# A change to a kernel

A Trainium2 kernel in Tile for eight cores. Each change is traced through the code before it is run; then its result is given, and at the end why.

## The inputs

From the reference program:

~~~python
D_MODEL = 1024
BATCH = 1
SEQ = 1024
DEPTH = 2
CHUNK = 64
N_META = 16
N_MIXERS = 2
EPS = 1e-6
GLA_HEADS = 4
GLA_KEY = D_MODEL // 2
GLA_DK = GLA_KEY // GLA_HEADS
GLA_DV = D_MODEL // GLA_HEADS
GLA_GATE_RANK = 16
GLA_TAU = 16.0
GLA_IN = 2 * GLA_KEY + 2 * D_MODEL
ATT_HEADS = 8
ATT_HEAD_DIM = D_MODEL // ATT_HEADS
KV_LATENT = 256
IDX_HEADS = 8
IDX_DIM = 64
TOPK_MAX = 256
Q_BLOCK = 128
DSA_IN = ATT_HEADS * ATT_HEAD_DIM + KV_LATENT + IDX_HEADS * IDX_DIM + IDX_DIM + IDX_HEADS
REL_BUCKETS = 32
REL_MAX_DIST = 128
D_FF = -(-(8 * D_MODEL) // (3 * 256)) * 256
N_GLA = (DEPTH + 1) // 2
N_DSA = DEPTH // 2
kernel_name = "hybrid_gla_dsa_streaming_trunk"
_drawn_inputs = setup_float32
def setup_float32(seed: int = 0) -> dict:
    key = jax.random.key(0)
    ks = jax.random.split(key, 20)
    nrm = lambda k, shape, fan_in: jax.random.normal(k, shape, jnp.float32) * fan_in ** -0.5
    gain = lambda k, shape: 1.0 + 0.05 * jax.random.normal(k, shape, jnp.float32)
    return {
        "x": jax.random.normal(ks[0], (BATCH, SEQ, D_MODEL), jnp.float32),
        "meta": jax.random.normal(ks[1], (N_META, D_MODEL), jnp.float32),
        "norm_mix": gain(ks[2], (DEPTH, D_MODEL)),
        "norm_ffn": gain(ks[3], (DEPTH, D_MODEL)),
        "norm_final": gain(ks[4], (D_MODEL,)),
        "gla_w_in": nrm(ks[5], (N_GLA, D_MODEL, GLA_IN), D_MODEL),
        "gla_w_a1": nrm(ks[6], (N_GLA, D_MODEL, GLA_GATE_RANK), D_MODEL),
        "gla_w_a2": nrm(ks[7], (N_GLA, GLA_GATE_RANK, GLA_KEY), GLA_GATE_RANK),
        "gla_b_a": 0.1 * jax.random.normal(ks[8], (N_GLA, GLA_KEY), jnp.float32),
        "gla_g_out": gain(ks[9], (N_GLA, D_MODEL)),
        "gla_w_out": nrm(ks[10], (N_GLA, D_MODEL, D_MODEL), D_MODEL),
        "dsa_w_in": nrm(ks[11], (N_DSA, D_MODEL, DSA_IN), D_MODEL),
        "dsa_g_kv": gain(ks[12], (N_DSA, KV_LATENT)),
        "dsa_w_uk": nrm(ks[13], (N_DSA, ATT_HEADS, KV_LATENT, ATT_HEAD_DIM), KV_LATENT),
        "dsa_w_uv": nrm(ks[14], (N_DSA, ATT_HEADS, KV_LATENT, ATT_HEAD_DIM), KV_LATENT),
        "dsa_w_out": nrm(ks[15], (N_DSA, ATT_HEADS * ATT_HEAD_DIM, D_MODEL), ATT_HEADS * ATT_HEAD_DIM),
        "rel_bias": 0.5 * jax.random.normal(ks[16], (REL_BUCKETS, ATT_HEADS), jnp.float32),
        "ffn_w_in": nrm(ks[17], (DEPTH, D_MODEL, 2 * D_FF), D_MODEL),
        "ffn_w_out": nrm(ks[18], (DEPTH, D_FF, D_MODEL), D_FF),
    }
def setup_float32(seed=0):
    import zlib
    import numpy as np
    out = dict(_drawn_inputs(seed))
    spreads = {}
    factors = {'dsa_g_kv': 6.639}
    for name, (base, spread) in spreads.items():
        noise = np.random.default_rng([zlib.crc32(name.encode()), seed]).standard_normal(out[name].shape)
        drawn = base * np.exp(spread * noise) if base else spread * noise
        out[name] = __import__('jax').numpy.asarray(drawn.astype(out[name].dtype))
    for name, factor in factors.items():
        out[name] = (out[name] * factor).astype(out[name].dtype)
    return out
def setup_inputs():
    return {k: jnp.asarray(v).astype(jnp.bfloat16) for k, v in setup_float32(0).items()}
~~~

## The kernel

This version passes the check below. Parts that the changes do not touch are left out, as marked.

~~~python
import ml_dtypes
import numpy as np
import concourse.bass as bass
import concourse.tile as tile
from concourse import mybir
from concourse.replica_groups import get_cc_xor_peer_info
F32 = mybir.dt.float32
F32R = mybir.dt.float32r
BF = mybir.dt.bfloat16
F16 = mybir.dt.float16
AF = mybir.ActivationFunctionType
ALU = mybir.AluOpType
AX = mybir.AxisListType
D = 1024
# ... lines 15 to 17 left out
BIG = 1.0e18
# ... lines 19 to 55 left out
def kernel(tc, ins, outs):
    nc = tc.nc
    V, S, G, T, Y = nc.vector, nc.scalar, nc.gpsimd, nc.tensor, nc.sync
# ... lines 59 to 66 left out
    vhd = V.partition_id() // 2
    gpid = G.partition_id()
# ... lines 69 to 71 left out
    with contextlib.ExitStack() as top:
# ... lines 73 to 75 left out
        dram = top.enter_context(tc.tile_pool(name="dram", bufs=1, space=bass.MemoryType.DRAM))
# ... lines 77 to 81 left out
        def refine(pool, y, m, shape, tg):
            t = pool.tile(shape, F32, name="nt" + tg)
            V.tensor_tensor(t[:], y, y, ALU.mult)
            V.scalar_tensor_tensor(t[:], t[:], -0.5, m, ALU.mult, ALU.mult)
            V.scalar_tensor_tensor(y, t[:], 1.5, y, ALU.add, ALU.mult)
# ... lines 87 to 89 left out
        qch, is_a, is_b = percore[:, 0:1], percore[:, 1:2], percore[:, 2:3]
        identb = ctile([128, 128], BF, "identb")
        identh = ctile([128, 128], F16, "identh")
# ... lines 93 to 101 left out
        for i in range(8):
            G.memset(io8[:, i : i + 1], 255.0 - i)
        hT = wk.tile([128, 8, 2, 66], F32, name="hT")
        with contextlib.ExitStack() as st:
# ... lines 106 to 110 left out
            for t in range(4):
                Y.dma_start(out=xr[:, t, :], in_=x[0, bass.ds(half * 512 + t * 128, 128), :])
# ... lines 113 to 118 left out
            G.dma_start(out=gv2[0:16, :], in_=ins["norm_ffn"].rearrange("a (k p) -> (a k) p", p=128))
            G.dma_start(out=gv2[16:18, :], in_=ins["dsa_g_kv"].rearrange("a (k p) -> (a k) p", p=128))
            G.dma_start(out=gv2[18:20, :], in_=ins["gla_g_out"].rearrange("a (k p) -> (a k) p", p=128))
            w3 = ins["gla_w_in"][0].rearrange("(k p) c -> p k c", p=128)
            wkv = pa.tile([128, 8, 400], BF, name="wkv")
            for b in range(2):
                sl = slice(4 * b, 4 * b + 4)
                Y.dma_start(out=wkv[:, sl, 0:128], in_=w3[:, sl, bass.ds(hd * 128 + 512, 128)])
                Y.dma_start(out=wkv[:, sl, 128:384], in_=w3[:, sl, bass.ds(hd * 256 + 1024, 256)])
# ... lines 128 to 132 left out
            G.dma_start(out=wa2[0:16, :], in_=ins["gla_w_a2"][0])
            G.dma_start(out=wa2[16:17, :], in_=ins["gla_b_a"][:, :])
# ... lines 135 to 138 left out
            G.dma_start(out=rb[:], in_=ins["rel_bias"][:, :])
            G.dma_start(out=ohs[:], in_=oh_d[:, :])
            wq = pa.tile([128, 8, 128], BF, name="wq")
            wr = pa.tile([128, 8, 256], BF, name="wr")
            Y.dma_start(out=wq[:], in_=w3[:, :, bass.ds(hd * 128, 128)])
            Y.dma_start(out=percore[:], in_=per_d[bass.ds(pid, 1), :, :].rearrange("a p c -> (a p) c"))
            Y.dma_start(out=wr[:], in_=w3[:, :, bass.ds(hd * 256 + 2048, 256)])
            xo = pa.tile([128, D], BF, name="xo")
            mo = pa.tile([2, D], BF, name="mo")
            Y.dma_start(out=xo[0:64, :], in_=x[0, bass.ds(pid * 64, 64), :])
            Y.dma_start(out=xo[64:128, :], in_=x[0, bass.ds(pid * 64 + 512, 64), :])
            Y.dma_start(out=mo[:], in_=meta[bass.ds(pid * 2, 2), :])
# ... lines 151 to 153 left out
            V.tensor_copy(identh[:], ident)
# ... lines 155 to 164 left out
            V.tensor_copy(pick[:, 0:1], pick[:, bass.ds(vhd * 2, 1)])
# ... lines 166 to 202 left out
            def square(t):
                n, src = (128, xr[:, t, :]) if t < 4 else (16, mr[:])
                junk = pa2.tile([128, D], F32, name="junk", tag="junk")
                S.activation(junk[0:n, :], src, AF.Square, accum_out=ss[0:n, t : t + 1])
            for ko in range(8):
                tp = ps.tile([128, 528], BF, name="tp", **(dict(tag=f"kv{ko % 4}") if ko % 4 > 1 else dict(tag="a", bufs=2)))
# ... lines 209 to 213 left out
                S.activation(hh[:, ko, :], tp[:], AF.Copy, scale=gT[:, ko : ko + 1])
                V.scalar_tensor_tensor(hl[:, ko, :], tp[:], gT[:, ko : ko + 1], hh[:, ko, :], ALU.mult, ALU.subtract)
# ... lines 216 to 229 left out
            V.tensor_scalar(ms[:], ss[:], 1.0 / D, EPS, ALU.mult, ALU.add)
            S.activation(rs[:], ms[:], AF.Ln)
            S.activation(rs[:], rs[:], AF.Exp, scale=-0.5)
# ... lines 233 to 254 left out
            def v_rows(t):
                S.activation(vsb[:, t, :], kvp[t][:, 128:384], AF.Copy, scale=rs2[:, t : t + 1])
# ... lines 257 to 273 left out
            V.tensor_reduce(msum[0:16, 0, :], mmp[0:16, 0].rearrange("p a w -> p w a"), AX.X, ALU.add)
# ... lines 275 to 280 left out
            for b in range(2):
                V.tensor_scalar(na[:, H[b]], zp[:, H[b]], 0.0, None, ALU.max)
                V.scalar_tensor_tensor(na[:, H[b]], zp[:, H[b]], 0.0, na[:, H[b]], ALU.min, ALU.subtract)
                S.activation(na[:, H[b]], na[:, H[b]], AF.Exp)
# ... lines 285 to 291 left out
            for b in range(2):
                S.activation(na[:, H[b]], na[:, H[b]], AF.Ln, bias=1.0)
            V.tensor_scalar(nm[:], zm[:], 0.0, None, ALU.max)
            V.scalar_tensor_tensor(nm[:], zm[:], 0.0, nm[:], ALU.min, ALU.subtract)
            for b in range(2):
                V.scalar_tensor_tensor(gsb[:, H[b]], zp[:, H[b]], 0.0, na[:, H[b]], ALU.min, ALU.subtract)
            S.activation(nm[:], nm[:], AF.Exp)
            S.activation(nm[:], nm[:], AF.Ln, bias=1.0)
            V.scalar_tensor_tensor(gm[:], zm[:], 0.0, nm[:], ALU.min, ALU.subtract)
# ... lines 301 to 307 left out
            for b in range(2):
                q_mm(b)
                T.matmul(rcp[:, H[b]], umat, gsb[:, H[b]], start=True, stop=True)
                S.activation(
                    ee[:, 2 * b : 2 * b + 2, :].rearrange("p a b -> p (a b)"), rcp[:, H[b]], AF.Exp, scale=1.0 / 16.0
# ... lines 313 to 327 left out
            V.tensor_reduce(msum[:, 1:7, :], mmp[:, 1:7].rearrange("p s a w -> p s w a"), AX.X, ALU.add)
# ... lines 329 to 333 left out
            S.activation(dec[:], totp[:], AF.Exp, scale=1.0 / 16.0)
# ... lines 335 to 338 left out
            smeta = pa.tile([128, 256], F32, name="smeta")
# ... lines 340 to 342 left out
            for c in range(8):
# ... lines 344 to 346 left out
                if c == 0:
                    V.tensor_copy(loc[:, 0, :], kvo)
                    G.tensor_copy(cum[:, 0:1], dec[:, 0:1])
                else:
                    V.scalar_tensor_tensor(state[c], state[c - 1], dec[:, c : c + 1], kvo, ALU.mult, ALU.add)
                    G.tensor_tensor(cum[:, c : c + 1], cum[:, c - 1 : c], dec[:, c : c + 1], ALU.mult)
                if c in (1, 3, 5):
                    q_mm(3 + c // 2)
                if c == 1:
                    rcm = ps.tile([128, 16], F32, name="rcm", tag="a", bufs=2)
                    T.matmul(rcm[:], gm[:], umat[0:16, 0:16], start=True, stop=True)
                    S.activation(kdm[:], rcm[:], AF.Exp, scale=1.0 / 16.0)
# ... lines 359 to 364 left out
                if c == 5:
                    smp = ps.tile([128, 256], F32, name="smp", tag="a", bufs=2)
                    T.matmul(smp[:], mrow[:, 0:128], mrow[:, 128:384], start=True, stop=True)
                    S.copy(smeta[:], smp[:])
            for ko in (6, 7):
                q_mm(ko)
            G.tensor_copy(sfin[:, 256:257], cum[:, 7:8])
            sall = pa.tile([128, 8, 257], F32, name="sall")
            with tc.collective(replica_groups=GROUPS, shared_outs=[sall[:]], sems=1) as cc:
                inc = cc.remote_dma_broadcast_einops(sall[:], sfin[:], remote_sem=cc.sems[0], repeat="R p f -> S p R f")
                cc.wait_inc(cc.sems[0], inc, acquire=[sall[:]])
# ... lines 376 to 384 left out
                o = ps.tile([128, 256], F32, name="rp", tag="m", bufs=2)
                for ko in range(8):
                    for src in (hh, hl):
                        T.matmul(
                            o[:],
                            src[:, ko, t * 128 : (t + 1) * 128],
                            wr[:, ko, :],
                            start=ko == 0 and src is hh,
                            stop=ko == 7 and src is hl,
                        )
                return o
            def r_gate(t, o):
                S.activation(srg[:, t, :], o[:], AF.Silu, scale=rs[:, t : t + 1])
            def residual(k2):
                tp = ps.tile([128, 2, 132], BF, name="tpo", tag="a", bufs=2)
                for k in range(2):
                    ko = 2 * k2 + k
                    T.transpose(tp[:, k, 0:128], xo[:, ko * 128 : (ko + 1) * 128], identb[:])
                    T.transpose(tp[:, k, 128:130], mo[:, ko * 128 : (ko + 1) * 128], identb[0:2, 0:2])
                S.copy(hT[:, 2 * k2 : 2 * k2 + 2, :, 0:64], tp[:, :, 0:128].rearrange("p k (a b) -> p k a b", a=2))
                for a in range(2):
                    V.tensor_copy(hT[:, 2 * k2 : 2 * k2 + 2, a, 64:66], tp[:, :, 128:130])
            rp0 = r_mm(0)
            comb = pa.tile([128, 8, 2, 2, 66], F16, name="comb")
            omp = ps.tile([128, 2, 16], F32, name="omp", tag="a", bufs=2)
            for e in range(2):
                T.matmul(omp[:, e, :], smeta[:, e * 128 : (e + 1) * 128], qm[:], start=True, stop=True)
            omr = pa.tile([128, 2, 16], F32, name="omr")
            omq = pa.tile([128, 2, 16], F32, name="omq")
# ... lines 414 to 419 stand in the diff
                T.matmul(
                    op[c // 2][p0 : p0 + 64, :],
                    qT[:, c * 64 : (c + 1) * 64],
                    state[c],
                    start=True,
                    stop=False,
                    skip_group_check=True,
                )
                if c == 3:
                    osp = ps.tile([128, 16], F32, name="osp", tag="a", bufs=2)
                    for e in range(2):
                        T.matmul(osp[:], onesf[:], omq[:, e, :], start=e == 0, stop=e == 1)
                    mm = pa.tile([128, 16], F32, name="mm")
                    my = pa.tile([128, 1, 16], F32, name="my")
                    V.tensor_scalar(mm[:], osp[:], 1.0 / 256.0, EPS, ALU.mult, ALU.add)
                    S.activation(my[:, 0, :], mm[:], AF.Ln)
# ... lines 436 to 447 stand in the diff
            oy = pa.tile([128, 4], F32, name="oy")
            ot = pa.tile([128, 4], F32, name="ot")
            ojk = pa.tile([128, 256], F32, name="ojk")
            for t in range(4):
                T.matmul(
                    op[t][:], qc[:, t * 128 : (t + 1) * 128], sin[:], start=False, stop=True, skip_group_check=True
                )
                S.activation(ojk[:], op[t][:], AF.Square, accum_out=oss[:, t : t + 1])
            gps2 = ps.tile([128, 20], BF, name="gps2", tag="a", bufs=2)
            T.transpose(gps2[:], gv2[:], identb[0:20, 0:20])
            V.tensor_copy(gT[:, 16:36], gps2[:])
            V.tensor_tensor(om[:], oss[:], rs2n[:, 0:4], ALU.mult)
            S.activation(oy[:], om[:], AF.Ln, bias=epsc[:, 0:1])
            S.activation(oy[:], oy[:], AF.Exp, scale=-0.5)
            act_set("silu_and_others")
            V.tensor_scalar(om[:], om[:], EPS, None, ALU.add)
            V.tensor_tensor(ot[:], oy[:], oy[:], ALU.mult)
            V.tensor_tensor(oy[:], oy[:], rs[:, 0:4], ALU.mult)
            V.scalar_tensor_tensor(ot[:], ot[:], -0.5, om[:], ALU.mult, ALU.mult)
            V.scalar_tensor_tensor(oy[:], ot[:], 1.5, oy[:], ALU.add, ALU.mult)
            def head_gate(t):
                f = pa2.tile([128, 256], F32, name="ogf", tag="ogf", bufs=4)
                V.scalar_tensor_tensor(f[:], op[t][:], oy[:, t : t + 1], srg[:, t, :], ALU.mult, ALU.mult)
                return f
            def flip(t, f):
                tpc = []
                for e in range(2):
                    o = ps.tile([128, 128], F32, name="tpc", **(dict(tag="a", bufs=2) if e else dict(tag=f"kv{t}")))
                    T.transpose(o[:], f[:, e * 128 : (e + 1) * 128], ident)
                    tpc.append(o[:].rearrange("p (s w) -> p s w", w=64))
                for e in range(2):
                    S.activation(comb[:, 2 * t : 2 * t + 2, 0, e, 0:64], tpc[e], AF.Copy, scale=gT[:, 34 + e : 35 + e])
                for e in range(2):
                    hi, lo = [comb[:, 2 * t : 2 * t + 2, a, e, 0:64] for a in range(2)]
                    V.scalar_tensor_tensor(lo, tpc[e], gT[:, 34 + e : 35 + e], hi, ALU.mult, ALU.subtract)
# ... lines 483 to 496 left out
            for e in range(2):
# ... lines 498 to 501 left out
                V.scalar_tensor_tensor(lo, src, g, hi, ALU.mult, ALU.subtract)
# ... lines 503 to 508 left out
            for c in range(5):
                tb = ps.tile([8, 416], F32, name="tb", **(dict(tag="m", bufs=2) if c < 2 else dict(tag=f"kv{c - 2}")))
# ... lines 511 to 515 left out
            G.dma_start(out=tabd[:], in_=tabs[:])
            ogr = wk.tile([128, 8, 264], F16, name="ogr", tag="oh")
# ... lines 518 to 533 left out
        kc = pw2.tile([128, 1040], F32, name="kc")
        bias = pw1.tile([128, 8, 1040], BF, name="bias")
        ukT = pw1.tile([128, 8, 2, 128], BF, name="ukT")
        def load_dsa():
            for r in range(2):
                Y.dma_start(out=wkd[:, :, r * 64 : r * 64 + 64], in_=src[:, :, 1792:1856])
            Y.dma_start(out=wd[:, :, 1280:1864], in_=src[:, :, 1280:1864])
            Y.dma_start(out=wd[:, :, 0:1280], in_=src[:, :, 0:1280])
            Y.dma_start(out=uk[:], in_=ins["dsa_w_uk"][0].rearrange("h (e p) d -> p h e d", p=128))
            Y.dma_start(out=uv[:], in_=ins["dsa_w_uv"][0].rearrange("h (e p) d -> p h e d", p=128))
            Y.dma_start(out=kc[:], in_=kc_d[0:1, :].to_broadcast([128, 1040]))
        def acc_banks(ps, nm):
            t = [ps.tile([128, 512], F32, name=f"{nm}{b}", tag=f"acc{b}") for b in range(3)]
            return t, [
                t[b][:, 0 : n * 132].rearrange("p (a w) -> p a w", a=n) for b, n in enumerate((3, 3, 2))
            ]
        pbc = contextlib.ExitStack()
        psbc = pbc.enter_context(tc.psum_pool(name="psBC", bufs=1))
        accBt, accB = acc_banks(psbc, "accB")
        rv = ogr[:].rearrange("p r (a e w) -> p r a e w", a=2, e=2)
        for m in range(8):
            o = accBt[m // 3][:, (m % 3) * 132 : (m % 3) * 132 + 132]
            for kk in range(8):
                for a in range(2):
                    T.matmul(
                        o,
                        wgo[:, kk, m * 128 : (m + 1) * 128],
                        rv[:, 2 * (kk // 2) : 2 * (kk // 2) + 2, a, kk % 2, :],
                        start=kk == 0 and a == 0,
# ... lines 563 to 569 stand in the diff
            for b, (k0, k1) in enumerate(((0, 3), (3, 6), (6, 8))):
                n = k1 - k0
                if add is not None:
                    V.tensor_tensor(src[:, k0:k1, :], src[:, k0:k1, :], add[b], ALU.add)
                S.activation(sq[:, k0:k1, :], src[:, k0:k1, :], AF.Square)
                G.tensor_tensor(
                    hg[:, k0:k1, :],
                    src[:, k0:k1, :],
                    gT[:, gcol + k0 : gcol + k1].unsqueeze(2).to_broadcast([128, n, ntok]),
                    ALU.mult,
                )
                for k in range(k0, k1):
                    T.matmul(sp[:], onesr[:], sq[:, k, :], start=k == 0, stop=k == 7)
            y = pool.tile([128, ntok], F32, name="y" + tg)
            m = pool.tile([128, ntok], F32, name="m" + tg)
            S.activation(y[:], sp[:], AF.Ln, bias=epsc[:, 0:1], scale=1.0 / D)
            S.activation(y[:], y[:], AF.Exp, scale=-0.5)
            if precise:
                V.tensor_scalar(m[:], sp[:], 1.0 / D, EPS, ALU.mult, ALU.add)
                refine(pool, y[:], m[:], [128, ntok], tg)
            yb = y[:].unsqueeze(1).to_broadcast([128, 2, ntok])
            for k2 in range(4):
                sl = slice(2 * k2, 2 * k2 + 2)
                if precise:
                    V.tensor_tensor(hg[:, sl, :], hg[:, sl, :], yb, ALU.mult)
                    S.copy(hi_out[:, sl, :], hg[:, sl, :])
                    G.tensor_tensor(lo_out[:, sl, :], hg[:, sl, :], hi_out[:, sl, :], ALU.subtract)
# ... lines 597 to 603 stand in the diff
            for b, (k0, k1) in enumerate(((0, 3), (3, 6), (6, 8))):
                n = k1 - k0
                V.tensor_tensor(src[:, k0:k1, :], src[:, k0:k1, :], add[b], ALU.add)
                V.tensor_tensor(
                    hg[:, k0:k1, :],
                    src[:, k0:k1, :],
                    gT[:, gcol + k0 : gcol + k1].unsqueeze(2).to_broadcast([128, n, 132]),
                    ALU.mult,
                )
                S.copy(hi[:, k0:k1, :], hg[:, k0:k1, :])
                S.activation(sq[:, k0:k1, :], src[:, k0:k1, :], AF.Square)
                (G if b < 2 else V).tensor_tensor(lo[:, k0:k1, :], hg[:, k0:k1, :], hi[:, k0:k1, :], ALU.subtract)
            for k in range(8):
                T.matmul(sp[:], onesr[:], sq[:, k, :], start=k == 0, stop=k == 7)
            y = pool.tile([128, 132], F32, name="y" + tg)
            m = pool.tile([128, 132], F32, name="m" + tg)
            S.activation(y[:], sp[:], AF.Ln, bias=epsc[:, 0:1], scale=1.0 / D)
            S.activation(y[:], y[:], AF.Exp, scale=-0.5)
            V.tensor_scalar(m[:], sp[:], 1.0 / D, EPS, ALU.mult, ALU.add)
            refine(pool, y[:], m[:], [128, 132], tg)
            return y, hg
        def ffn_load(i, j, pool=ffp):
            w = pool.tile([128, 8, 2, 256], BF, name="fw", tag="fw")
            src = ins["ffn_w_in"][i].rearrange("(k p) c -> p k c", p=128)
            Y.dma_start(out=w[:, :, 0, :], in_=src[:, :, j * 256 : (j + 1) * 256])
            Y.dma_start(out=w[:, :, 1, :], in_=src[:, :, FF + j * 256 : FF + (j + 1) * 256])
            w2 = pool.tile([128, 2, D], BF, name="fw2", tag="fw2")
            Y.dma_start(
                out=w2[:], in_=ins["ffn_w_out"][i, j * 256 : (j + 1) * 256, :].rearrange("(a p) c -> p a c", p=128)
# ... lines 633 to 641 left out
        ) as ps:
            hh = pc.tile([128, 8, 132], BF, name="hhc")
            hl = pc.tile([128, 8, 132], F16, name="hlc")
# ... lines 645 to 648 left out
            def down(j, hi, lo):
                w2 = fl[j][1]
                for a in range(2):
                    for m in range(8):
                        b = m // 3
                        o = accCt[b][:, (m % 3) * 132 : (m % 3) * 132 + 132]
                        for src in (hi, lo):
# ... lines 656 to 663 left out
                            started.add(b)
            def tables():
                for blk in range(2):
                    off = (960 - 512 * blk) - gpid * 64
                    for c0, w, d in ((0, 1024, 16), (1024, 16, 0)):
                        win = tabd[:, bass.ds(off + d, w + 63)]
                        srcb = bass.AP(
                            tensor=win.tensor, offset=win.offset, ap=[[1, 64], [2080, 8], [1, w]]
                        )
                        G.dma_start(out=bias[blk * 64 : blk * 64 + 64, :, c0 : c0 + w], in_=srcb)
# ... lines 674 to 679 left out
            for j in range(11):
# ... lines 681 to 694 left out
                up = pc2.tile([128, 2, 132], F32, name="up", tag="up")
                V.tensor_tensor(sg[:], gu[0][:], yb, ALU.mult)
                S.activation(sg[:], sg[:], AF.Silu)
                V.tensor_tensor(up[:], gu[1][:], yb, ALU.mult)
                V.tensor_tensor(sg[:], sg[:], up[:], ALU.mult)
                ahi = pc2.tile([128, 2, 132], F16, name="ahi", tag="ahi")
                alo = pc2.tile([128, 2, 132], BF, name="alo", tag="alo")
                S.copy(ahi[:], sg[:])
                V.tensor_tensor(alo[:], sg[:], ahi[:], ALU.subtract)
                pend.append((j, ahi, alo))
                if j == 1:
                    tables()
                if len(pend) > 1:
                    down(*pend.pop(0))
            act_set(LNEXP)
            down(*pend.pop(0))
        oT = wk.tile([128, 8, 128], F16, name="oT")
        wdo = cst.tile([128, 8, D], BF, name="wdo", tag="wo")
        Y.dma_start(out=wdo[:], in_=ins["dsa_w_out"][0].rearrange("(k p) c -> p k c", p=128))
        PIECES = ((0, 512, 0, 64), (512, 512, 66, 64), (1024, 16, 64, 2))
        with contextlib.ExitStack() as st:
            pd = st.enter_context(tc.sbuf_pool(name="pd", bufs=1))
            pdr = tc.alloc_tile_pool(name="pdr", bufs=1, side="right")
            hh = pdr.tile([128, 8, 132], BF, name="hhd")
            hl = pdr.tile([128, 8, 132], F16, name="hld")
            hn = pdr.tile([128, 8, 132], F16, name="hnd")
            hv = [t[:].rearrange("p k (a b) -> p k a b", a=2)[:, :, :, 0:64] for t in (hh, hl, hn)]
            kall = pdr.tile([128, 8, 264], F16, name="kall")
# ... lines 723 to 729 stand in the diff
            pjs = contextlib.ExitStack()
            psJ = pjs.enter_context(tc.psum_pool(name="psJ", bufs=1, side="right"))
            qa = pd.tile([128, 4, 128], F16, name="qa")
            qb = pd.tile([128, 4, 128], F16, name="qb")
            def idx_mm(qp, j, i):
                for ko in range(8):
                    T.matmul(
                        qp[:],
                        wd[:, ko, 1280 + j * 128 : 1408 + j * 128],
                        hv[i][:, ko],
                        start=ko == 0 and i == 0,
                        stop=ko == 7 and i == 1,
                    )
            def idx_new():
                return psJ.tile([128, 2, 64], F32, name="qpi", tag="pj", bufs=2)
            def idx_out(j, qp):
                qf = pd.tile([128, 2, 64], F32, name="qf", tag="qf", bufs=2)
                V.tensor_tensor(qf[:], qp[:], y[:].rearrange("p (a b) -> p a b", a=2)[:, :, 0:64], ALU.mult)
                qpf = qf[:].rearrange("p a b -> p (a b)")
                S.copy(qa[0:64, j, :], qpf[0:64, :])
                S.copy(qb[64:128, j, :], qpf[64:128, :])
                V.tensor_tensor(qa[64:128, j, :], qpf[0:64, :], qa[0:64, j, :], ALU.subtract)
                V.tensor_tensor(qb[0:64, j, :], qpf[64:128, :], qb[64:128, j, :], ALU.subtract)
            pdn = contextlib.ExitStack()
            ps = pdn.enter_context(tc.psum_pool(name="psN", bufs=1))
            pdn.enter_context(
                tc.manual_schedule(
                    engines={mybir.EngineType.PE, mybir.EngineType.Activation, mybir.EngineType.DVE}
                )
            )
            wp2 = ps.tile([128, 512], F32, name="wp2")
# ... lines 761 to 768 stand in the diff
            ty = pd.tile([128, 132], F32, name="tyd")
            banks = [(0, 3), (3, 6), (6, 8)]
            for b, (k0, k1) in enumerate(banks):
                V.tensor_tensor(hT2[:, k0:k1, :], hT2[:, k0:k1, :], accC[b], ALU.add)
                S.activation(sq[:, k0:k1, :], hT2[:, k0:k1, :], AF.Square)
                if b == 0:
                    keep_warm(2)
                for k in range(k0, k1):
                    T.matmul(sp[:], onesr[:], sq[:, k, :], start=k == 0, stop=k == 7)
            def hi_part(b):
                k0, k1 = banks[b]
                S.copy(hh[:, k0:k1, :], hg[:, k0:k1, :])
            def lo_part(b, e):
                k0, k1 = banks[b]
                e.tensor_tensor(hl[:, k0:k1, :], hg[:, k0:k1, :], hh[:, k0:k1, :], ALU.subtract)
            for b, (k0, k1) in enumerate(banks):
                gb = gT[:, 8 + k0 : 8 + k1].unsqueeze(2).to_broadcast([128, k1 - k0, 132])
                V.tensor_tensor(hg[:, k0:k1, :], hT2[:, k0:k1, :], gb, ALU.mult)
            for b in range(3):
                hi_part(b)
            S.activation(y[:], sp[:], AF.Ln, bias=epsc[:, 0:1], scale=1.0 / D)
            S.activation(y[:], y[:], AF.Exp, scale=-0.5)
            lo_part(0, G)
            lo_part(1, V)
            lo_part(2, V)
            V.tensor_scalar(my[:], sp[:], 1.0 / D, EPS, ALU.mult, ALU.add)
            V.tensor_tensor(ty[:], y[:], y[:], ALU.mult)
            V.scalar_tensor_tensor(ty[:], ty[:], -0.5, my[:], ALU.mult, ALU.mult)
            V.scalar_tensor_tensor(y[:], ty[:], 1.5, y[:], ALU.add, ALU.mult)
# ... lines 798 to 812 left out
            ks = pd.tile([128, 2, 132], F16, name="ks")
            ky = pd.tile([128, 132], F32, name="ky")
            V.tensor_tensor(ky[:], kp[:], y[:], ALU.mult)
            S.copy(ks[:, 0, :], ky[:])
            V.tensor_tensor(ks[:, 1, :], ky[:], ks[:, 0, :], ALU.subtract)
# ... lines 818 to 822 left out
            for k2 in range(4):
                sl = slice(2 * k2, 2 * k2 + 2)
                V.tensor_tensor(
                    hn[:, sl, :], hg[:, sl, :], y[:].unsqueeze(1).to_broadcast([128, 2, 132]), ALU.mult
# ... lines 827 to 829 left out
            V.tensor_scalar(negm[:], kc[:], qch, -BIG, ALU.is_gt, ALU.mult)
# ... lines 831 to 834 left out
            ):
# ... lines 836 to 851 left out
                ws = pd.tile([128, 8], F32, name="ws")
                V.tensor_scalar(ws[:], wp[:], 8.0**-0.5 * 0.125 * 2.0**-40, None, ALU.mult)
# ... lines 854 to 863 left out
                csq = pd.tile([128, 2, 132], F32R, name="csq")
                S.activation(csq[:], cpz[:], AF.Square)
                def send_latent():
# ... lines 867 to 869 left out
                    cy = pd.tile([128, 132], F32, name="cy")
                    S.activation(cy[:], cps[:], AF.Ln, bias=epsc[:, 0:1], scale=1.0 / 256.0)
                    S.activation(cy[:], cy[:], AF.Exp, scale=-0.5)
                    cs = pd.tile([128, 2, 132], F16, name="cs")
                    for e in range(2):
                        V.scalar_tensor_tensor(
                            cs[:, e, :], cpz[:, e, :], gT[:, 32 + e : 33 + e], cy[:], ALU.mult, ALU.mult
                        )
                    with tc.collective(replica_groups=GROUPS, shared_outs=[call[:]], sems=1) as cc:
                        inc = cc.remote_dma_broadcast_einops(
                            call[:], cs[:].rearrange("p a w -> p (a w)"), remote_sem=cc.sems[0], repeat="R p f -> S p R f"
                        )
                        cc.wait_inc(cc.sems[0], inc, acquire=[call[:]])
                kv5 = kall[:].rearrange("p r (a w) -> p r a w", a=2)
                for h in range(8):
                    spp = ps.tile([128, 1040], F32, name="spp", tag="sc", bufs=2, padded_shape=[128, 1536])
                    j = h // 2
                    for c0, n, w0, ww in PIECES:
                        T.matmul(
                            spp[:, c0 : c0 + n],
                            (qa, qb)[h % 2][:, j, :],
                            kv5[:, :, 0, w0 : w0 + ww],
                            start=True,
                            stop=False,
                        )
                        T.matmul(
                            spp[:, c0 : c0 + n],
                            (qa, qb)[h % 2][:, j, :],
                            kv5[:, :, 1, w0 : w0 + ww],
# ... lines 899 to 930 stand in the diff
                    for ko in range(8):
                        T.matmul(
                            qp[:], wd[:, ko, h * 128 : (h + 1) * 128], hv[2][:, ko], start=ko == 0, stop=ko == 7
                        )
                    S.copy(qs[:, h, :], qp[:].rearrange("p a b -> p (a b)"))
                scale_scores()
                for h in range(8):
                    qp = psJ.tile([128, 2, 128], F32, name="qpl", tag="pj", bufs=2)
                    for e in range(2):
                        T.matmul(qp[:, e, :], ukT[:, h, e, :], qs[:, h, :], start=True, stop=True)
                    S.activation(qlat[:, :, h, :], qp[:], AF.Copy, scale=128.0**-0.5)
                pdr.release()
                pw2.release()
                pl = st.enter_context(tc.sbuf_pool(name="pl", bufs=1, side="right", reuse_waits="tile"))
                lg = pl.tile([128, 8, 1040], F32, name="lg")
                prs = [pl.tile([128, 1152], F16, name=f"pr{i}") for i in range(3)]
                for pr in prs:
                    G.memset(pr[:, 1040:1152], 0.0)
                mid = [pd.tile([128, 3], F32, name=f"mid{i}") for i in range(2)]
                V.memset(mid[0][:, 0:1], 0.125)
                cnts = pd.tile([128, NR], F32, name="cnts")
                cj = pd.tile([128, 1040], F16, name="cj")
                for i in range(NR):
                    m, m2 = mid[i % 2], mid[(i + 1) % 2]
                    step = 0.25 * 0.5 ** (i + 2)
                    last = step if i == NR - 1 else 0.0
                    G.tensor_scalar(m[:, 1:2], m[:, 0:1], last - step, None, ALU.add)
                    G.tensor_scalar(m[:, 2:3], m[:, 0:1], last + step, None, ALU.add)
# ... lines 959 to 968 stand in the diff
                cnt = pd.tile([128, 1], F32, name="cnt")
                V.tensor_scalar(low[:], cnts[:], 0.0, -1.0e6, ALU.is_ge, ALU.mult)
                V.tensor_tensor_reduce(low[:], low[:], cnts[:], 1.0, -255.5, ALU.add, ALU.max, accum_out=cnt[:])
                V.tensor_scalar(cnt[:], cnt[:], 255.5, 248.0, ALU.add, ALU.max)
                eq = pd.tile([128, 8], F32, name="eq")
# ... lines 974 to 980 stand in the diff
                        for e in range(2):
                            T.matmul(
                                lp[:, c0 : c0 + n],
                                qlat[:, e, h, :],
                                cv5[:, :, e, w0 : w0 + ww],
                                start=e == 0,
                                stop=False,
                            )
                        T.matmul(lp[:, c0 : c0 + n], jb[:], bias[:, h, c0 : c0 + n], start=False, stop=True)
                    S.copy(lg[:, h, :], lp[:])
                cmeta = pd.tile([128, 2, 16], F16, name="cmeta")
                for e in range(2):
                    G.tensor_copy(cmeta[:, e, :].rearrange("p (r w) -> p r w", r=8), cv5[:, :, e, 64:66])
                for b in range(3):
                    kts = range(4 * b, min(4 * b + 4, 9))
                    n = 128 if b < 2 else 16
                    tpc = psJ.tile([128, 4, 2, 128], F16, name="tpk", tag="pj", bufs=2)
                    for e in range(2):
                        if b == 2:
                            T.transpose(tpc[0:16, 0, e, :], cmeta[:, e, :], identh[:])
                            continue
                        for r in range(8):
                            p0 = (r % 2) * 64
                            T.transpose(
                                tpc[p0 : p0 + 64, r // 2, e, :], cv5[:, r, e, 66 * b : 66 * b + 64], identh[:]
                            )
                    S.copy(crow[0:n, 4 * b : 4 * b + len(kts)], tpc[0:n, 0 : len(kts)])
            pjs.close()
            with tc.psum_pool(name="psE", bufs=2) as ps, tc.sbuf_pool(name="pe2", bufs=2) as pe2, tc.manual_schedule(
# ... lines 1010 to 1030 stand in the diff
                    for b in range(3):
                        kts = range(4 * b, min(4 * b + 4, 9))
                        pt = ps.tile([128, 4, 128], F32, name="pt", tag="pt", bufs=6)
                        for kt in kts:
                            T.matmul(
                                pt[:, kt - 4 * b, :], pr[:, kt * 128 : kt * 128 + 128], dg[:], start=True, stop=True
                            )
                        (V.tensor_copy if b == 0 else S.copy)(
                            pts[:, 4 * b : 4 * b + len(kts), :], pt[:, 0 : len(kts), :]
                        )
                    return pts
                def mix(h, pts):
                    up = ps.tile([128, 2, 128], F32, name="upE", tag="up", bufs=1)
                    for e in range(2):
                        for kt in range(9):
                            T.matmul(up[:, e, :], crow[:, kt, e, :], pts[:, kt, :], start=kt == 0, stop=kt == 8)
                    ul = pe2.tile([128, 2, 128], F16, name="ul", tag="ul")
                    S.copy(ul[:], up[:])
                    return ul
                def head(h, ul):
                    ov = ps.tile([128, 128], F32, name="ov", tag="ov", bufs=1)
                    for e in range(2):
                        T.matmul(ov[:], uv[:, h, e, :], ul[:, e, :], start=e == 0, stop=e == 1)
                    V.tensor_copy(oT[:, h, :], ov[:])
                s = [soft(0), soft(1)]
                d = [diag(*s[0])]
                s.append(soft(2))
                tt = turn(0, *d[0])
                d.append(diag(*s[1]))
# ... lines 1060 to 1074 left out
        with contextlib.ExitStack() as st:
# ... lines 1076 to 1080 left out
            for b in range(2):
# ... lines 1082 to 1092 left out
                V.tensor_tensor(
# ... lines 1094 to 1096 left out
                    ALU.add,
                )
            hh = pg.tile([128, 8, 128], F16, name="hhg")
# ... lines 1100 to 1109 left out
            G.memset(oall[:], 0.0)
# ... lines 1111 to 1143 left out
            hg = pg.tile([128, D], F32, name="hgf")
# ... lines 1145 to 1147 left out
            for n in range(2):
# ... lines 1149 to 1153 left out
                V.tensor_tensor(hrow[:, half_n], hrow[:, half_n], acc[n][:], ALU.add)
                S.activation(fsq[:, half_n], hrow[:, half_n], AF.Square, accum_out=fs[:, n : n + 1])
                (V, G)[n].tensor_tensor(hg[:, half_n], hrow[:, half_n], gnf[:, half_n], ALU.mult)
            fm = pg.tile([128, 1], F32, name="fm")
            fy = pg.tile([128, 1], F32, name="fy")
            V.tensor_tensor(fm[:], fs[:, 0:1], fs[:, 1:2], ALU.add)
            S.activation(fy[:], fm[:], AF.Ln, bias=epsc[:, 0:1], scale=1.0 / D)
            S.activation(fy[:], fy[:], AF.Exp, scale=-0.5)
            ob = pg.tile([128, D], BF, name="ob")
            S.activation(ob[:, 0:320], hg[:, 0:320], AF.Copy, scale=fy[:, 0:1])
            V.tensor_scalar(ob[:, 320:D], hg[:, 320:D], fy[:], None, ALU.mult)
# ... lines 1165 to 1196 left out
~~~

## The check

Each version is built for the chip and then run in the instruction-level simulator with its race detector on. The run must end, and the outputs must be finite and agree with the reference within bounds. A version can fail by a data race, a semaphore race, a deadlock, NaN or inf, wrong values, a read of memory that it has not written, or a refusal by the build. The simulator fills memory that was never written with NaN and refuses most reads of bytes that still belong to an earlier tile. Tile gives a tile its slot at its first write; tiles of one tag take their slots in the order in which the code first writes them, while other ready work may be reordered; a deadlock over slots is found when the kernel is built.

## Change 1, to the kernel above

~~~diff
--- before.py
+++ after.py
@@ -414,6 +414,12 @@
             er = pa.tile([128, 2, 16], F32, name="er")
             V.tensor_copy(omr[:], omp[:])
             V.tensor_tensor(omq[:], omr[:], omr[:], ALU.mult)
+            mine = sall[:, bass.ds(vhd * 2, 1), :].rearrange("p a f -> p (a f)")
+            cb = pa.tile([128, 1], F32, name="cb")
+            sin = pa.tile([128, 256], F32, name="sin")
+            V.scalar_tensor_tensor(cb[:], mine[:, 256:257], is_b, is_a, ALU.mult, ALU.add)
+            V.tensor_scalar(sin[:], smeta[:], cb[:], None, ALU.mult)
+            V.scalar_tensor_tensor(sin[:], mine[:, 0:256], is_b, sin[:], ALU.mult, ALU.add)
             op = [ps.tile([128, 256], F32, name=f"op{t}", tag=f"kv{t}") for t in range(4)]
             for c in range(8):
                 p0 = (c % 2) * 64
@@ -436,12 +442,6 @@
                     S.activation(my[:, 0, :], my[:, 0, :], AF.Exp, scale=-0.5)
                     refine(pa, my[:, 0, :], mm[:], [128, 16], "m")
                     V.tensor_tensor(omr[:], omr[:], my[:].to_broadcast([128, 2, 16]), ALU.mult)
-            mine = sall[:, bass.ds(vhd * 2, 1), :].rearrange("p a f -> p (a f)")
-            cb = pa.tile([128, 1], F32, name="cb")
-            sin = pa.tile([128, 256], F32, name="sin")
-            V.scalar_tensor_tensor(cb[:], mine[:, 256:257], is_b, is_a, ALU.mult, ALU.add)
-            V.tensor_scalar(sin[:], smeta[:], cb[:], None, ALU.mult)
-            V.scalar_tensor_tensor(sin[:], mine[:, 0:256], is_b, sin[:], ALU.mult, ALU.add)
             residual(0)
             oss = pa.tile([128, 4], F32, name="oss")
             om = pa.tile([128, 4], F32, name="om")
@@ -563,7 +563,7 @@
                         stop=kk == 7 and a == 1,
                     )
         def norm_T(pool, ps, ps_tag, src, gcol, ntok, precise, hi_out, lo_out, tg, add=None):
-            big = dict(tag="rl", bufs=3) if tg == "d" else {}
+            big = dict(tag="rl", bufs=5) if tg == "d" else {}
             sq = pool.tile([128, 8, ntok], F32R, name="sq" + tg, **big)
             hg = pool.tile([128, 8, ntok], F32, name="hg" + tg, **big)
             sp = ps.tile([128, ntok], F32, name="sp" + tg, tag=ps_tag, bufs=2 if ps_tag == "pj" else 1)
@@ -597,7 +597,7 @@
                 else:
                     V.tensor_tensor(hi_out[:, sl, :], hg[:, sl, :], yb, ALU.mult)
         def norm_raw(pool, ps, src, add, gcol, hi, lo, tg):
-            big = dict(tag="rl", bufs=3) if tg == "d" else {}
+            big = dict(tag="rl", bufs=5) if tg == "d" else {}
             sq = pool.tile([128, 8, 132], F32R, name="sq" + tg, **big)
             hg = pool.tile([128, 8, 132], F32, name="hg" + tg, **big)
             sp = ps.tile([128, 132], F32, name="sp" + tg, tag="sp")
@@ -723,7 +723,6 @@
             call = pd.tile([128, 8, 264], F16, name="call")
             qlat = pd.tile([128, 2, 8, 128], F16, name="qlat")
             sc = pd.tile([128, 1040], F32, name="sc")
-            sc2 = pd.tile([128, 1040], F32, name="sc2")
             crow = pd.tile([128, 9, 2, 128], F16, name="crow")
             G.memset(crow[:, 8], 0.0)
             negm = pd.tile([128, 1040], F32, name="negm")
@@ -761,8 +760,8 @@
             def keep_warm(n):
                 for _ in range(n):
                     T.matmul(wp2[:], identb[:], wd[:, 0, 0:512], start=True, stop=True)
-            sq = pd.tile([128, 8, 132], F32R, name="sqd", tag="rl", bufs=3)
-            hg = pd.tile([128, 8, 132], F32, name="hgd", tag="rl", bufs=3)
+            sq = pd.tile([128, 8, 132], F32R, name="sqd", tag="rl", bufs=5)
+            hg = pd.tile([128, 8, 132], F32, name="hgd", tag="rl", bufs=5)
             sp = ps.tile([128, 132], F32, name="spd")
             y = pd.tile([128, 132], F32, name="yd")
             my = pd.tile([128, 132], F32, name="myd")
@@ -899,32 +898,35 @@
                             start=False,
                             stop=True,
                         )
-                    rl = pd.tile([128, 1040], F32, name="rl", tag="rl", bufs=3)
+                    rl = pd.tile([128, 1040], F32, name="rl", tag="rl", bufs=5)
                     S.activation(rl[:], spp[:], AF.Relu)
                     if h == 0:
                         send_latent()
-                        G.tensor_scalar(sc2[:], rl[:], ws[:, 0:1], None, ALU.mult)
-                        G.tensor_tensor(negm[:], negm[:], sc2[:], ALU.add)
+                    if h in (0, 2, 4):
+                        V.tensor_scalar(rl[:], rl[:], ws[:, h : h + 1], None, ALU.mult)
+                        G.tensor_tensor(negm[:], negm[:], rl[:], ALU.add)
                     elif h == 1:
                         V.tensor_scalar(sc[:], rl[:], ws[:, 1:2], None, ALU.mult)
                     else:
                         V.scalar_tensor_tensor(sc[:], rl[:], ws[:, h : h + 1], sc[:], ALU.mult, ALU.add)
                 cv5 = call[:].rearrange("p r (e w) -> p r e w", e=2)
                 us = pd.tile([128, 1040], F16, name="us")
+                scp = pd.tile([128, 1040], F32, name="scp", tag="rl", bufs=5)
                 lo0 = pd.tile([128, 1], F32, name="lo0")
                 hi0 = pd.tile([128, 1], F32, name="hi0")
                 inv = pd.tile([128, 1], F32, name="inv")
-                off = pd.tile([128, 1], F32, name="off")
+                nlo = pd.tile([128, 1], F32, name="nlo")
                 lo1 = pd.tile([128, 1], F32, name="lo1")
                 V.tensor_tensor_reduce(sc[:], sc[:], negm[:], 1.0, -3.0e38, ALU.add, ALU.max, accum_out=hi0[:])
                 V.tensor_reduce(lo0[:], sc[:, 0:256], AX.X, ALU.min)
-                G.tensor_scalar(lo1[:], lo0[:], -0.5 * BIG, None, ALU.max)
+                G.tensor_scalar(nlo[:], lo0[:], -1.0, None, ALU.mult)
+                G.tensor_scalar(lo1[:], lo0[:], -0.5 * BIG, lo0[:], ALU.max, ALU.subtract)
                 V.tensor_tensor(inv[:], hi0[:], lo0[:], ALU.subtract)
                 V.tensor_scalar(inv[:], inv[:], 1.0e-20, 4.004, ALU.max, ALU.mult)
                 V.reciprocal(inv[:], inv[:])
-                V.scalar_tensor_tensor(off[:], lo0[:], -1.0, inv[:], ALU.mult, ALU.mult)
+                V.tensor_scalar(us[:], sc[:], lo0[:], inv[:], ALU.subtract, ALU.mult)
                 def scale_scores():
-                    S.activation(us[:], sc[:], AF.Relu, bias=off[:, 0:1], scale=inv[:, 0:1])
+                    S.activation(scp[:], sc[:], AF.Identity, bias=nlo[:, 0:1])
                 qs = pd.tile([128, 8, 128], F16, name="qs")
                 for h in range(8):
                     qp = psJ.tile([128, 2, 64], F32, name="qpa", tag="pj", bufs=2)
@@ -959,10 +961,8 @@
                     V.tensor_scalar(cj[:], us[:], m[:, 0:1], -255.5, ALU.is_ge, ALU.add, accum_out=cnts[:, i : i + 1])
                     V.tensor_scalar(m2[:, 0:1], cnts[:, i : i + 1], m[:, 1:2], m[:, 2:3], ALU.max, ALU.min)
                 hib = mid[NR % 2][:, 0:1]
-                above = pd.tile([128, 1040], BF, name="above")
-                V.tensor_scalar(above[:], us[:], hib, -BIG, ALU.is_ge, ALU.mult)
-                tmp = pd.tile([128, 1040], F32, name="tmp", tag="rl", bufs=3)
-                V.tensor_tensor(tmp[:], above[:], sc[:], ALU.add)
+                tmp = pd.tile([128, 1040], F32, name="tmp", tag="rl", bufs=5)
+                V.scalar_tensor_tensor(tmp[:], us[:], hib, scp[:], ALU.is_lt, ALU.mult)
                 m8 = pd.tile([128, 8], F32, name="m8")
                 V.max(m8[:], tmp[:])
                 low = pd.tile([128, NR], F32, name="low")
@@ -974,7 +974,7 @@
                 V.tensor_scalar(eq[:], io8[:], cnt[:], -2.0 * BIG, ALU.not_equal, ALU.mult)
                 thr = pd.tile([128, 1], F32, name="thr")
                 V.tensor_tensor_reduce(eq[:], eq[:], m8[:], 1.0, lo1[:, 0:1], ALU.add, ALU.max, accum_out=thr[:])
-                V.tensor_scalar(negm[:], sc[:], thr[:], -BIG, ALU.is_lt, ALU.mult)
+                V.tensor_scalar(negm[:], scp[:], thr[:], -BIG, ALU.is_lt, ALU.mult)
                 for h in range(8):
                     lp = ps.tile([128, 1040], F32, name="lp", tag="sc", bufs=2, padded_shape=[128, 1536])
                     for c0, n, w0, ww in PIECES:
@@ -1010,21 +1010,17 @@
                 engines={mybir.EngineType.PE, mybir.EngineType.Activation, mybir.EngineType.DVE}
             ):
                 def soft(h):
-                    mx = pe2.tile([128, 1], F32, name="mx", tag="mx")
+                    nmx = pe2.tile([128, 1], F32, name="nmx", tag="nmx")
                     V.tensor_tensor_reduce(
-                        lg[:, h, :], lg[:, h, :], negm[:], 1.0, -3.0e38, ALU.add, ALU.max, accum_out=mx[:]
+                        lg[:, h, :], lg[:, h, :], negm[:], -1.0, 3.0e38, ALU.add, ALU.min, accum_out=nmx[:]
                     )
-                    nmx = pe2.tile([128, 1], F32, name="nmx", tag="nmx")
-                    G.tensor_scalar(nmx[:], mx[:], -1.0, None, ALU.mult)
                     pr = prs[h % 3]
                     sm = pe2.tile([128, 1], F32, name="sm", tag="sm", bufs=4)
-                    S.activation(pr[:, 0:1040], lg[:, h, :], AF.Exp, bias=nmx[:, 0:1], accum_out=sm[:])
+                    S.activation(pr[:, 0:1040], lg[:, h, :], AF.Exp, bias=nmx[:, 0:1], scale=-1.0, accum_out=sm[:])
                     return pr, sm
                 def diag(pr, sm):
-                    ri = pe2.tile([128, 1], F32, name="ri", tag="ri")
-                    V.reciprocal(ri[:], sm[:])
                     dg = pe2.tile([128, 128], F16, name="dgr", tag="dgr", bufs=3)
-                    V.tensor_scalar(dg[:], identh[:], ri[:], None, ALU.mult)
+                    G.tensor_scalar(dg[:], identh[:], sm[:], None, ALU.divide)
                     return pr, dg
                 def turn(h, pr, dg):
                     pts = pe2.tile([128, 9, 128], F16, name="ptS", tag="ptS")
~~~

### Trace

1. Hunks in order.
 - `mine`, `cb`, `sin` move above the `op` loop (reads of `sall`, `smeta`, `percore`).
 - Tag `rl` goes from 3 to 5 slots in `norm_T`, `norm_raw`, the `sq`/`hg` pair and the `rl` tiles.
 - `sc2` goes.
 - Heads 0, 2, 4 are scaled in place on `V` and summed into `negm` on `G`.
 - New `scp` (F32, tag `rl`); `off` becomes `nlo`; `lo1` is made relative to `lo0`; `us` is now made by `V`, without Relu.
 - `above` goes; `tmp` becomes a masked product; the last mask reads `scp`.
 - `soft` negates its logits and takes a minimum; `diag` divides on `G`.

2. Moved block. Who writes the bytes that it reads? `sall` is filled by the broadcast, and `cc.wait_inc(cc.sems[0], inc, acquire=[sall[:]])` stands earlier in the code. `smeta` is written by `S.copy(smeta[:], smp[:])` at c == 5, `percore` by an early DMA. Could `V` block the send that it waits for? `sfin` is the source and the send precedes this block, so each core has sent before its `V` reaches the read. The later reader, `T.matmul(op[t][:], qc..., sin[:]...)`, follows the writes. Closed.

3. Slots of tag `rl`. A slot holds 8·132·4 = 4224 bytes; an `rl` tile needs 4160. First writes run sq, hg, rl0, rl1, rl2 into five slots; rl3 takes the slot of sq, whose last readers are the `sp` matmuls; rl4 takes that of hg, whose last printed reader is the `hn` product, earlier in the code. A middle trip, rl5, takes a freed slot, for example rl0's after the `G` add of head 0; rl7 likewise, for example that of rl2, also read by `G`. `scp` is first written at `scale_scores()`, before `tmp`, and both get freed rl slots. Does `G` depend on something behind rl5? Its adds need `negm` and an rl already scaled by an earlier `V` instruction, so no cycle shows. All printed uses of the tag say `bufs=5`.

4. Space: two slots add 8448 bytes; `sc2` (4160) and `above` (2080) leave. Net growth is about 2208 bytes per partition. The total cannot be formed from the printed lines.

5. Heads. `h in (0, 2, 4)` feeds `negm`, h == 1 initialises `sc`, and 3, 5, 6, 7 add to `sc`. All eight appear once. `V.tensor_tensor_reduce(sc, sc, negm, ..., ALU.add, ALU.max)` joins the halves. The in-place `V` write precedes the `G` read, an order that Tile tracks through the tile. Sum intact.

6. Threshold algebra. Now `scp = sc - lo0`, and `lo1 = max(lo0, -0.5*BIG) - lo0`.
 - Row with a masked key among the first 256 columns: lo0 is -1e18, visible scp is about 1e18, masked scp is 0, and lo1 is 0.5e18. The last comparison keeps visible keys.
 - Row without one: lo1 is 0; scp of the first 256 columns is at least 0, so the 256th largest is nonnegative. `tmp = (us < hib) * scp` puts 0 where the old code put -BIG. Zeros rank no higher than a wanted nonnegative value, so the selected entry of `m8` stays correct.
 
 `negm` reads `scp` against a threshold from the same `scp`. No wrong value appears here.

7. Softmax. The reduce with scale -1 yields -(lg + negm) in `lg` and its minimum, minus the maximum, in `nmx`; then `S.activation(..., AF.Exp, bias=nmx, scale=-1.0)` is exp(lg + negm - max). Masked: exp of about -1e18 is 0. `sm` is at least 1, so `divide` gives 0 or a finite reciprocal; `identh` and `sm` lie in SBUF, which `G` can reach. Its readers are the `turn` matmuls, ordered through the tile. Closed.

8. `us`. The old line was `S.activation(us[:], sc[:], AF.Relu, bias=off, scale=inv)`; the Relu turned every masked column into 0 before the F16 store. The new one is `V.tensor_scalar(us[:], sc[:], lo0[:], inv[:], ALU.subtract, ALU.mult)`, with no lower clamp. What is stored for a masked column of a row whose first 256 columns are all visible?
 - `negm` starts as `(kc > qch) * -BIG`, BIG = 1e18, so sc there is -1e18.
 - lo0 is a real score, scaled through `ws` by 2^-40 (about 9e-13), so sc - lo0 is about -1e18.
 - inv = 1/(4.004·max(hi0 - lo0, 1e-20)). With a range near 1e-12 this is about 2.5e11; even with a range of 1 it is 0.25.
 - The product is thus between about -2.5e17 and -2.5e29 and fits fp32.
 - `us = pd.tile([128, 1040], F16, name="us")`: the largest finite F16 magnitude is 65504. An ordinary conversion yields -inf.

9. Does such a row exist? `kc` holds what the mask compares with the per-query `qch`; its data lines are left out. The loads give a core token rows pid·64 and pid·64+512, so the second half of the rows lies at token 512 or later. Under a causal chunk mask the first 256 columns are visible to them while later columns are not, except on the last core. The bound lo0 over `sc[:, 0:256]` is useful for such rows. So cores other than the last meet the case in many partitions.

10. Does the infinity harm a result? `is_ge` against `m` gives 0, as the Relu's 0 did; `is_lt` against `hib` gives 1, and the product takes `scp`, -1e18, finite. The outputs themselves would stay right. It is still an infinity written into a tile on the way. The Trainium skill page on VectorE says that compute is FP32 internal; it does not say that a narrowing to fp16 saturates. The old version kept this tile within 0 and 0.25.

11. `scp` for the same columns is F32, about -1e18, finite. `AF.Identity` takes a per-partition bias, and the Trainium skill's ScalarE page lists identity among the cheap functions present in every set, so no table switch follows.

12. Weighing. Ordering, slots, head coverage, threshold and softmax algebra close. The one exposed access is `us`, whose unclamped masked entries exceed F16 range on every schedule. If the simulator inspects written intermediates for infinities, the run should stop there; if it looks only at outputs or the conversion saturates, the comparisons absorb the value and the version would pass. The forecast leans to an infinity on the way.

Verdict before the run: it produces NaN or inf (chance of passing: 45 in 100).

### Result

The version was refused by the build.

~~~text
AssertionError: tensor_scalar on nc.gpsimd: op0=divide and op1=bypass must each be one of bypass, add, subtract, mult, max, min, is_equal, is_gt, is_ge, is_le, is_lt, the Pool engine's TENSOR_SCALAR op set (neuron-cc: NCC_IXCG966 "Instruction engine check failed (Pool)"; a bit-vector op pair is a Vector-engine-only form there, NCC_IBIR766). not_equal and the bit-vector ops run on nc.vector.tensor_scalar; divide, pow, mod and abs_max on neither engine's tensor_scalar
~~~

## Trying a fix

The assertion names `tensor_scalar on nc.gpsimd` with `op0=divide and op1=bypass`: the Pool engine's set for this instruction has `mult`, `subtract`, `max` and comparisons, but no divide, and the message adds that `nc.vector.tensor_scalar` has none either. The change set this off in `diag`, where `G.tensor_scalar(dg[:], identh[:], sm[:], None, ALU.divide)` replaced a `V.reciprocal` and a multiply. Moving the divide back to `V` would therefore be refused too. The repair has to supply 1/sm by an instruction that exists: `V.reciprocal` into a [128, 1] tile `ri`, as before the change. The product with `identh` can stay on `G`, since mult is in the set, so the change keeps its move of the wide operation. The other printed `G.tensor_scalar` calls use mult, add, max and subtract, all legal.

~~~diff
--- before.py
+++ after.py
@@ -1021,5 +1021,7 @@
                 def diag(pr, sm):
                     dg = pe2.tile([128, 128], F16, name="dgr", tag="dgr", bufs=3)
-                    G.tensor_scalar(dg[:], identh[:], sm[:], None, ALU.divide)
+                    ri = pe2.tile([128, 1], F32, name="ri", tag="ri")
+                    V.reciprocal(ri[:], sm[:])
+                    G.tensor_scalar(dg[:], identh[:], ri[:], None, ALU.mult)
                     return pr, dg
                 def turn(h, pr, dg):
~~~

Reciprocal on `V` followed by mult on `G` gives the same diagonal within rounding, and both are allowed. The tag `ri` takes two tiny slots; each is freed by the `G` product that precedes the `turn` matmuls, so no slot cycle appears. What the refusal may have hidden remains: about 2208 more bytes per partition from the five `rl` slots, and the infinities in the F16 tile `us`, which only comparisons read. Passing is somewhat more likely than not. Chance of passing: 66 in 100.

The patched version produced NaN or inf.

~~~text
concourse.bass_interp.WorkerFailure: Worker process crashed during simulation: 2 (exit code 1), 3 (exit code 1), 4 (exit code 1), 5 (exit code 1), 6 (exit code 1), 7 (exit code 1)
Worker 2 raised bass_rust.NonfiniteError: us_2720 has 24576 nonfinite elements, 18.461538461538463%
(The other workers' errors are in this exception's `raised`, and on stderr.)
~~~

### A second try, on top of the first

The first fault is gone: the build accepted `diag`, and another fault that it hid now shows, the one of step 8. The message names `us`, with 24576 nonfinite elements of 128·1040. That is 64·384, likely the masked columns of 64 rows whose first 256 are visible. There sc is -1e18 and `lo0` a real score, so subtract and mult give -2.5e17 or lower, beyond F16's 65504. The change's `V.tensor_scalar(us[:], sc[:], lo0[:], inv[:], ALU.subtract, ALU.mult)` dropped the Relu and set it off. The repair has to supply a floor of 0 before the narrowing, a third operation. `scp` already holds sc - lo0 in F32, so `us` can be made from it on `V` with mult by `inv` and max with 0, directly after `scp` is written.

~~~diff
--- before.py
+++ after.py
@@ -925,7 +925,7 @@
                 V.tensor_scalar(inv[:], inv[:], 1.0e-20, 4.004, ALU.max, ALU.mult)
                 V.reciprocal(inv[:], inv[:])
-                V.tensor_scalar(us[:], sc[:], lo0[:], inv[:], ALU.subtract, ALU.mult)
                 def scale_scores():
                     S.activation(scp[:], sc[:], AF.Identity, bias=nlo[:, 0:1])
+                    V.tensor_scalar(us[:], scp[:], inv[:], 0.0, ALU.mult, ALU.max)
                 qs = pd.tile([128, 8, 128], F16, name="qs")
                 for h in range(8):
~~~

Masked products stay finite in fp32, at most about 1e38 in magnitude even with the 1e-20 floor, and max turns them into 0 before F16; visible values stay near 0 to 0.25. `scale_scores()` runs before the bisection reads `us`, and no space is added. The new `V` wait on `scp` closes no cycle, since what `scp` needs (`sc`, `nlo`, a freed slot and the `S.copy` calls into `qs` before it) does not wait for `us`. A later part has not yet run, so some risk stays. Chance of passing: 82 in 100.

The patched version passed the check.

The run bears out both repairs together: the build accepts `diag`, and no nonfinite `us` or later fault shows. It does not test the split of 24576 into 64·384, which guesses at left-out mask and row data; the patched version was not run on a chip. For the check, the patch cures both faults. It gives up the single-instruction division and makes `us` wait for `scp`.

## Why change 1 failed

Two rules decide the case. The first comes from the build's message: a Pool `tensor_scalar` takes only operations of Pool's own set. Before the change the reciprocal and the multiply on `V` kept `diag` within what the build accepts. The second is shown by the run of the first patched version: the simulator stops at a nonfinite element of an intermediate tile, even if only comparisons read it. The old Relu kept `us` within F16.

On a chip. The build refuses this version, so no program exists and nothing reaches a chip.

The trace in hindsight. Step 7 went wrong. It quoted the new softmax, reached `divide`, checked the value (`sm` at least 1) and the memory (`identh` and `sm` in SBUF), and closed without asking whether Pool's `tensor_scalar` has the operation. The diff showed cause for doubt: the removed lines took `V.reciprocal(ri[:], sm[:])` and a `mult`, and the other printed Pool `tensor_scalar` lines use only `mult`, `add`, `max` and `subtract`.

Step 8 holds: once the build accepted `diag`, the run stopped at `us`. The patched version makes `us` from `scp` with a floor of 0.

Step 9 is wrong to set the last core apart: under the causal chunk mask that it assumes, that core's first-half rows, tokens 448 to 511, see all of the first 256 columns and not columns 512 to 1023, so it meets the case too. Step 6 holds. Step 2 reaches a right end by a wrong reason: `cc.wait_inc` holds no engine, and the order of the code does not make a core send before its `V` reaches the read of `sall`. That read itself waits for the count, and the moved block cannot block the send because the writes of `sfin` stand before it in the code and need nothing from it. Step 12 left open whether the simulator inspects written intermediates; here it stopped at the intermediate tile `us`. It ranked that fault first and listed no build refusal, which comes before any run.

To carry over. When a change moves an elementwise operation to Pool or gives `tensor_scalar` a new ALU op, check that op against the set that the engine's instruction accepts, in addition to operand memory and values. When it drops a clamp before a store to F16, bound the masked elements too: an infinity in an intermediate tile fails the check even if only comparisons read it.
